# A change to a kernel

A Trainium2 kernel in Tile. Each change is traced through the code before it is run; then its result is given, and at the end why.

## The inputs

From the reference program:

~~~python
D_MODEL = 1024
BATCH = 1
SEQ = 512
DEPTH = 1
MIX_WIDTH = D_MODEL
NSA_WIDTH = MIX_WIDTH // 2
NSA_HEAD_DIM = 64
NSA_HEADS = NSA_WIDTH // NSA_HEAD_DIM
NSA_KV_HEADS = 2
NSA_GROUP = NSA_HEADS // NSA_KV_HEADS
NSA_KV_WIDTH = NSA_KV_HEADS * NSA_HEAD_DIM
CMP_STRIDE = 16
CMP_BLOCK = 2 * CMP_STRIDE
CMP_HIDDEN = 4 * NSA_HEAD_DIM
SEL_BLOCK = 64
N_SELECT = 16
WINDOW = 512
Q_BLOCK = 128
FORCED_SCORE = 1.0e4
MLSTM_WIDTH = MIX_WIDTH - NSA_WIDTH
MLSTM_HEADS = 4
MLSTM_V_DIM = MLSTM_WIDTH // MLSTM_HEADS
MLSTM_QK_DIM = MLSTM_V_DIM // 2
MLSTM_QK_WIDTH = MLSTM_HEADS * MLSTM_QK_DIM
MLSTM_CHUNK = 64
CONV_WIDTH = 4
REL_BUCKETS = 32
REL_MAX_DISTANCE = 128
MEM_TOKENS = 256
XATTN_HEADS = 4
XATTN_HEAD_DIM = D_MODEL // XATTN_HEADS
D_FF = -(-8 * D_MODEL // (3 * 256)) * 256
NORM_EPS = 1e-6
NEG_INF = -1.0e30
IN_WIDTH = sum(IN_SIZES)
IN_OFFSETS = tuple(int(o) for o in np.cumsum(IN_SIZES)[:-1])
kernel_name = 'hymba_nsa_mlstm_hybrid_layer'
~~~

The reference program's inputs, by name, type and shape:

~~~text
x: float32 [1, 512, 1024]
mem: float32 [1, 256, 1024]
rel_bias: float32 [8, 32]
mix_norm_pre: float32 [1, 1024]
w_in: float32 [1, 1024, 2848]
cmp_pos_k: float32 [1, 32, 64]
cmp_pos_v: float32 [1, 32, 64]
cmp_w1_k: float32 [1, 2048, 256]
cmp_w2_k: float32 [1, 256, 64]
cmp_w1_v: float32 [1, 2048, 256]
cmp_w2_v: float32 [1, 256, 64]
conv_w: float32 [1, 4, 512]
conv_b: float32 [1, 512]
mlstm_gate_bias: float32 [1, 2, 4]
mlstm_norm: float32 [1, 512]
w_out: float32 [1, 1024, 1024]
mix_norm_post: float32 [1, 1024]
xattn_norm_pre: float32 [1, 1024]
mem_norm: float32 [1, 1024]
w_xq: float32 [1, 1024, 1024]
w_xkv: float32 [1, 1024, 2048]
w_xo: float32 [1, 1024, 1024]
xattn_norm_post: float32 [1, 1024]
ffn_norm_pre: float32 [1, 1024]
w_gate_up: float32 [1, 1024, 5632]
w_down: float32 [1, 2816, 1024]
ffn_norm_post: float32 [1, 1024]
~~~

## The kernel

This version passes the check below. Parts that the changes do not touch are left out, as marked.

~~~python
import math
from contextlib import ExitStack
import concourse.bass as bass
import concourse.tile as tile
from concourse import mybir
from concourse._compat import with_exitstack
F32 = mybir.dt.float32
F32R = mybir.dt.float32r
AF = mybir.ActivationFunctionType
OP = mybir.AluOpType
AX = mybir.AxisListType
P = 128
S = 512
D = 1024
NT = S // P
KT = D // P
HD = 64
NH = 8
M = 256
FF = 2816
EPS = 1e-6
BIG = 1.0e30
DBG = None
# ... lines 24 to 40 left out
def hybrid_layer(ctx, tc, a, out):
    nc = tc.nc
    ENT = ctx.enter_context
    cst = ENT(tc.tile_pool(name="cst", bufs=1))
    rp = ENT(tc.tile_pool(name="rp", bufs=2))
    wp = ENT(tc.tile_pool(name="wp", bufs=4))
    tp = ENT(tc.tile_pool(name="tp", bufs=4))
    sl = ENT(tc.tile_pool(name="sl", bufs=6))
    yp = ENT(tc.tile_pool(name="yp", bufs=16))
    gp = ENT(tc.tile_pool(name="gp", bufs=24))
    sm = ENT(tc.tile_pool(name="sm", bufs=1))
    dr = ENT(tc.tile_pool(name="dr", bufs=1, space=bass.MemoryType.DRAM))
    psum = tc.tile_pool(name="psA", bufs=1, space=bass.MemoryType.PSUM, reuse_waits="tile")
    ps = psum.__enter__()
    BUFS = {"sc": 3, "tr": 2, "pv": 1, "d": 2}
    POOLPRE = False
    XP = 400
    AP = 400
    MP = 400
    x, mem = a["x"][0], a["mem"][0]
    def dbg(name, ap):
        if DBG is not None:
            DBG(nc, name, ap)
    def bank(tag, name=None):
        return ps.tile([P, 512], F32, tag=tag, name=name or "bk_" + tag, bufs=BUFS[tag])
    def slot(shape, dt=F32, name="slot"):
        return sl.tile(shape, dt, tag="S", name=name)
    def gran(shape=(P, 512), dt=F32, name="gran"):
        return gp.tile(list(shape), dt, tag="G", name=name)
    def ygran(shape=(P, 512), dt=F32, name="y"):
        return yp.tile(list(shape), dt, tag="Y", name=name)
    def sgran(shape=(P, 512), dt=F32, name="s"):
        return gp.tile(list(shape), dt, tag="s", name=name, bufs=7)
    def w4(shape, dt=F32, name="w4"):
        return wp.tile(shape, dt, tag="W", name=name)
    def x4(shape, dt=F32, name="x4"):
        return tp.tile(shape, dt, tag="T", name=name)
    def rawt(shape, name="raw"):
        return rp.tile(shape, F32, tag="raw", name=name)
    def small(shape, name, bufs=2):
        return sm.tile(shape, F32, tag=name, name=name, bufs=bufs)
    def split(hi, lo, src, eng=None, scale=None):
        if scale is None:
            nc.scalar.activation(hi, src, AF.Copy)
            (eng or nc.vector).tensor_tensor(lo, src, hi.bitcast(F32), op=OP.subtract)
        else:
            nc.scalar.activation(hi, src, AF.Copy, scale=scale)
            nc.vector.scalar_tensor_tensor(lo, src, scale, hi.bitcast(F32), op0=OP.mult, op1=OP.subtract)
    def kview(w):
        return w.rearrange("(k p) c -> p k c", p=P)
    w_in = a["w_in"][0]
    wv = kview(w_in)
    cc = cst.tile([P, 257], F32, name="cc")
    nc.scalar.dma_start(cc[:, 0:128], a["consts"][:, 0:128])
    ident, cmask, rowmask = cc[:, 0:128], cc[:, 128:256], cc[:, 256:257]
    mhalf = cst.tile([P, 8], F32, name="mhalf")
    nc.vector.memset(mhalf, -0.5)
    def gain_bc(ap):
        g = [sgran(name="gain") for _ in range(2)]
        for n in range(2):
            nc.scalar.dma_start(g[n], ap[:, 512 * n:512 * n + 512].to_broadcast([P, 512]))
        return g
    class Big:
        def __init__(self, name="hT"):
            self.h = [slot([P, 4, 512], F32R, name=name + "h") for _ in range(2)]
            self.l = [slot([P, 4, 512], F32R, name=name + "l") for _ in range(2)]
        def hi(self, k, c0=0, c1=512):
            return self.h[k // 4][:, k % 4, c0:c1]
        def lo(self, k, c0=0, c1=512):
            return self.l[k // 4][:, k % 4, c0:c1]
        def store(self, g, c0, c1, src):
            split(self.h[g][:, :, c0:c1], self.l[g][:, :, c0:c1], src)
    class Fine:
        def __init__(self, name, n=512, take=None):
            self.name, self.n, self.t, self.take = name, n, {}, take or gran
        def get(self, k):
            if k not in self.t:
                if self.n == 512:
                    self.t[k] = tuple(self.take((P, 512), F32R, name=self.name + q) for q in "hl")
                else:
                    g = gran((P, 2, self.n), F32R, name=self.name)
                    self.t[k] = (g[:, 0, :], g[:, 1, :])
            return self.t[k]
        def hi(self, k, c0=0, c1=None):
            return self.get(k)[0][:, c0:c1 or self.n]
        def lo(self, k, c0=0, c1=None):
            return self.get(k)[1][:, c0:c1 or self.n]
    def rstd_of(ss, n, scale=None):
        e = small([P, n], "rs_e", 4)
        if scale is None:
            nc.vector.tensor_scalar(e, ss, EPS, None, op0=OP.add)
        else:
            nc.vector.tensor_scalar(e, ss, scale, EPS, op0=OP.mult, op1=OP.add)
        r = small([P, n], "rs_r", 4)
        nc.gpsimd.tensor_tensor(r, e, mhalf[:, 0:n], op=OP.pow)
        return r
    def prenorm(xi, i, gain, H, tag="tr"):
        ss = small([P, 1], "ss", 4)
        xn = x4([P, D], name="xn")
        nc.scalar.activation(xn, xi, AF.Square, scale=1.0 / 32.0, accum_out=ss)
        r = rstd_of(ss, 1)
        for g in range(2):
            c = slice(512 * g, 512 * g + 512)
            eng = nc.gpsimd if g == 1 and POOLPRE else nc.vector
            eng.scalar_tensor_tensor(xn[:, c], xi[:, c], r, gain[g], op0=OP.mult, op1=OP.mult)
            b = bank(tag, "bk_pn")
            for k in range(4):
                kk = 4 * g + k
                nc.tensor.transpose(b[:, 128 * k:128 * k + 128], xn[:, 128 * kk:128 * kk + 128], ident)
            b3 = b.rearrange("p (k t) -> p k t", k=4)
            H.store(g, 128 * i, 128 * i + 128, b3)
    def square_sum(ss, src, junk):
        nc.scalar.activation(junk, src, AF.Square, scale=1.0 / 32.0, accum_out=ss)
    def post_first(b, gain):
        t = gran(name="yo")
        ss = small([P, 1], "ss0", 4)
        square_sum(ss, b, t)
        nc.vector.tensor_scalar(ss, ss, EPS, None, op0=OP.add)
        nc.vector.tensor_tensor(t, b, gain[0], op=OP.mult)
        return t, ss
    def post_second(first, b, gain, xi, xo):
        t0, ss0 = first
        t1 = gran(name="yo")
        junk = x4([P, 512], name="pn")
        ss = small([P, 1], "ss1", 4)
        square_sum(ss, b, junk)
        nc.vector.tensor_tensor(t1, b, gain[1], op=OP.mult)
        e = small([P, 1], "rs_e", 4)
        nc.gpsimd.tensor_tensor(e, ss, ss0, op=OP.add)
        r = small([P, 1], "rs_r", 4)
        nc.gpsimd.tensor_tensor(r, e, mhalf[:, 0:1], op=OP.pow)
        for n, t in enumerate((t0, t1)):
            c = slice(512 * n, 512 * n + 512)
            nc.vector.scalar_tensor_tensor(xo[:, c], t, r, xi[:, c], op0=OP.mult, op1=OP.add)
    def mm3(o, wh, wl, xh, xl, start, stop):
        nc.tensor.matmul(o, lhsT=wl, rhs=xh, start=start, stop=False)
        nc.tensor.matmul(o, lhsT=wh, rhs=xl, start=False, stop=False)
        nc.tensor.matmul(o, lhsT=wh, rhs=xh, start=False, stop=stop)
    def dense_T(*args, **kw):
        for _ in dense_tiles(*args, **kw):
            pass
    def dense_tiles(w, c0, nt, X, evac, n=512, tag="d", eng=None):
        raw = rawt([P, KT, 128 * nt])
        if isinstance(c0, int):
            nc.sync.dma_start(raw, kview(w)[:, :, c0:c0 + 128 * nt])
        else:
            for j, c in enumerate(c0):
                nc.sync.dma_start(raw[:, :, 128 * j:128 * j + 128], kview(w)[:, :, c:c + 128])
        for j in range(nt):
            hi, lo = w4([P, KT, P], F32R, name="whi"), w4([P, KT, P], F32R, name="wlo")
            split(hi, lo, raw[:, :, 128 * j:128 * j + 128], eng)
            b = bank(tag, "bk_dT")
            for k in range(KT):
                mm3(b[:, 0:n], hi[:, k], lo[:, k], X.hi(k), X.lo(k), k == 0, k == KT - 1)
            evac(j, b)
            yield
    def dense_N(*args, **kw):
        for _ in dense_steps(*args, **kw):
            pass
    def dense_steps(w, c0, X, nt, evac, tag="d"):
        banks = [bank(tag, "bk_dN") for _ in range(nt)]
        for g in range(2):
            raw = rawt([P, 4, 512])
            nc.sync.dma_start(raw, kview(w)[:, 4 * g:4 * g + 4, c0:c0 + 512])
            for q in range(2):
                hi, lo = w4([P, 2, 512], F32R, name="whi"), w4([P, 2, 512], F32R, name="wlo")
                split(hi, lo, raw[:, 2 * q:2 * q + 2, :])
                if 2 * g + q:
# ... lines 209 to 213 left out
                        mm3(banks[i], X.hi(kk, *t), X.lo(kk, *t), hi[:, k], lo[:, k], kk == 0, kk == KT - 1)
        for i in range(nt):
            evac(i, banks[i])
    def hold(w, c0):
        W = []
        for g in range(2):
            raw = rawt([P, 4, 512])
            nc.sync.dma_start(raw, kview(w)[:, 4 * g:4 * g + 4, c0:c0 + 512])
            for k in range(4):
                W.append((gran((P, 512), F32R, name="whi"), gran((P, 512), F32R, name="wlo")))
                split(*W[-1], raw[:, k, :])
        return W
    def dense_R(W, X, nt, evac, tag="d"):
        for i in range(nt):
            b = bank(tag, "bk_dR")
            t = (128 * i, 128 * i + 128)
            for k in range(KT):
                mm3(b, X.hi(k, *t), X.lo(k, *t), *W[k], k == 0, k == KT - 1)
            evac(i, b)
    H = Big()
    g_row = sgran((1, 2, 256), name="g_row")
    g_row2 = sgran((1, 2, 256), name="g_row")
    ones = cst.tile([1, P], F32, name="ones")
    nc.vector.memset(ones, 1.0)
    g_in = []
    for n, g in enumerate((g_row, g_row2)):
        nc.scalar.dma_start(g.rearrange("o a b -> o (a b)"), a["mix_norm_pre"][:, 512 * n:512 * n + 512])
        b = bank("tr", "bk_g")
        nc.tensor.matmul(b, lhsT=ones, rhs=g.rearrange("o a b -> o (a b)"), start=True, stop=True)
        t = sgran(name="gain")
        nc.vector.tensor_copy(t, b)
        g_in.append(t)
    gb = cst.tile([P, 8], F32, name="gb")
    nc.scalar.dma_start(gb, a["mlstm_gate_bias"][0].rearrange("(o i) h -> o (i h)", o=1).to_broadcast([P, 8]))
    gt_all = cst.tile([P, NT, 24], F32, name="gt_all")
    gl = cst.tile([P, NT, 8], F32, name="gl")
    vst = [gran((P, 4, P), F32R, name="vst") for _ in range(NT)]
    mvx = []
    wa, wm = [], []
    xin = [None] * NT
    def load_x(i):
        if i % 2 == 0:
            xin[i] = slot([P, 2, D], name="xin")
            xin[i + 1] = xin[i][:, 1, :]
            xin[i] = xin[i][:, 0, :]
        nc.sync.dma_start(xin[i], x[128 * i:128 * i + 128, :])
    def load_a(g):
        raw = rawt([P, 4, 288])
        k = slice(4 * g, 4 * g + 4)
        nc.sync.dma_start(raw[:, :, 0:128], wv[:, k, 896:1024])
        nc.sync.dma_start(raw[:, :, 128:280], wv[:, k, 1152:1304])
        nc.sync.dma_start(raw[:, :, 280:288], wv[:, k, 2328:2336])
        for k in range(4):
            hi, lo = gran((P, 288), F32R, name="wah"), gran((P, 288), F32R, name="wal")
            split(hi, lo, raw[:, k, :])
            wa.append((hi, lo))
    def load_m(g):
        raw = rawt([P, 4, 512])
        nc.sync.dma_start(raw, wv[:, 4 * g:4 * g + 4, 1816:2328])
        for k in range(4):
            hi, lo = ygran((P, 512), F32R, name="wmh"), ygran((P, 512), F32R, name="wml")
            split(hi, lo, raw[:, k, :])
            wm.append((hi, lo))
    load_x(0)
    load_a(0)
# ... lines 279 to 286 left out
    rbT = cst.tile([33, NH], F32, name="rbT")
    nc.vector.memset(rbT, 1.0)
    with nc.allow_non_contiguous_dma(reason="256 numbers"):
        nc.scalar.dma_start(rbT[0:32, :], a["rel_bias"].rearrange("h b -> b h"))
    fb = w4([8, 384], name="fb")
# ... lines 292 to 294 left out
    fd = dr.tile([P, NH, 384], F32, name="fd")
# ... lines 296 to 299 left out
    def load_bias(h):
        nB[h] = ygran(name="nB")
        nc.sync.dma_start(nB[h][:, 256:512], bass.AP(tensor=fd.tensor, offset=fd.offset + 127 + 384 * h,
                                                       ap=[[NH * 384 - 1, P], [1, 256]]))
        nc.gpsimd.tensor_copy(nB[h][:, 0:256], nB[h][:, 256:257].to_broadcast([P, 256]))
    for i in range(NT):
        prenorm(xin[i], i, g_in, H)
    nc.scalar.dma_start(cc[:, 128:257], a["consts"][:, 128:257])
    for i in range(NT):
# ... lines 309 to 319 left out
        if i % 2 == 0:
            mvx.append(slot([P, 2, 4, 258], F32R, name="mvx"))
            nc.gpsimd.memset(mvx[-1][:, :, :, 256:258].bitcast(F32), 1.0)
        m = mvx[-1][:, i % 2]
        split(m[:, :, 0:128], m[:, :, 128:256], b.rearrange("p (h d) -> p h d", h=4))
# ... lines 325 to 332 left out
    nc.scalar.activation(e_, e_, AF.Exp, scale=-1.0)
    nc.vector.tensor_scalar(z_, e_, 2.0, None, op0=OP.add)
    nc.vector.reciprocal(z_, z_)
    nc.vector.tensor_tensor(z_, e_, z_, op=OP.mult)
    nc.vector.tensor_tensor(z2, z_, z_, op=OP.mult)
    nc.vector.tensor_scalar(p_, z2, 1.0 / 17.0, None, op0=OP.mult)
    for c in range(7, 0, -1):
        nc.vector.scalar_tensor_tensor(p_, p_, 1.0 / (2 * c + 1), z2, op0=OP.add, op1=OP.mult)
    nc.vector.scalar_tensor_tensor(p_, p_, 1.0, z_, op0=OP.add, op1=OP.mult)
    nc.vector.tensor_scalar(e_, f_, 0.0, None, op0=OP.min)
    nc.vector.scalar_tensor_tensor(f_, p_, -2.0, e_, op0=OP.mult, op1=OP.add)
    ir, lr, mr, br_ = (gran((4, 512), name="rows") for c in range(4))
    for c, dst in ((0, ir), (4, lr)):
        b = bank("tr", "bk_rows")
# ... lines 347 to 359 left out
    rd = dr.tile([4, 512], F32, name="rd")
# ... lines 361 to 364 left out
    ub = cst.tile([P, 14, 4], F32, name="ub")
    bu = bank("tr", "bk_bu")
    gap = small([4, NT, NT], "gap", 1)
    for j in range(NT):
        for i in range(j, NT):
# ... lines 370 to 372 left out
            if i > j:
                if i == j + 1:
                    nc.vector.tensor_copy(gap[:, j, i:i + 1], tot[:, j:j + 1])
                else:
                    nc.vector.tensor_tensor(gap[:, j, i:i + 1], gap[:, j, i - 1:i], tot[:, i - 1:i], op=OP.add)
                t = small([4, P], "ug")
                nc.vector.tensor_scalar(t, src, gap[:, j, i:i + 1], None, op0=OP.add)
                src = t
            nc.tensor.transpose(bu[:, c:c + 4], src, ident[0:4, 0:4])
# ... lines 382 to 384 left out
    pcT = cst.tile([P, NT, P], F32, name="pcT")
    def compressed(kv, i):
# ... lines 387 to 394 left out
        pc = small([P, n, 32], "pc")
        nc.gpsimd.memset(pc, 0.0)
        x0 = 384 - 128 * i + 31
        for h in range(n):
# ... lines 399 to 404 left out
        sc = small([P, n, 1], "sc")
        nc.vector.tensor_reduce(sc, v, axis=AX.X, op=OP.add)
# ... lines 407 to 409 left out
        if i == 0:
            nc.vector.tensor_scalar(cf, cf, rowmask, None, op0=OP.mult)
        nc.vector.tensor_tensor(v, v, cf.to_broadcast([P, n, nv]), op=OP.mult)
        b = bank("tr", "bk_pcT")
        nc.tensor.transpose(b[:, 0:128], pc.rearrange("p h c -> p (h c)"), ident)
        nc.scalar.activation(pcT[:, i], b[:, 0:128], AF.Copy)
    cw = cst.tile([P, 4, 4], F32, name="cw")
    cb = cst.tile([P, 4], F32, name="cb")
    hn = cst.tile([P, 4], F32, name="hn")
    with nc.allow_non_contiguous_dma(reason="a few numbers per channel"):
        for c in range(4):
            nc.scalar.dma_start(cw[:, c, :], a["conv_w"][0][:, 128 * c:128 * c + 128].rearrange("w p -> p w"))
        nc.scalar.dma_start(cb, a["conv_b"][0].rearrange("(c p) -> p c", p=P))
        nc.scalar.dma_start(hn, a["mlstm_norm"][0].rearrange("(c p) -> p c", p=P))
    nc.vector.tensor_scalar(hn, hn, 0.5, None, op0=OP.mult)
    zc, sg = {}, {}
    def ev_conv(base):
        def f(j, b):
            c = base + j
            u = gran(name="u")
            y = zc[c] = gran(name="zc")
            nc.scalar.activation(u, b, AF.Copy)
            nc.vector.tensor_scalar(y, u, cw[:, c, 3:4], cb[:, c:c + 1], op0=OP.mult, op1=OP.add)
            for w in range(3):
                d = 3 - w
                nc.vector.scalar_tensor_tensor(y[:, d:512], u[:, 0:512 - d], cw[:, c, w:w + 1], y[:, d:512],
                                               op0=OP.mult, op1=OP.add)
            nc.scalar.activation(u, y, AF.Tanh, scale=0.5)
            nc.vector.scalar_tensor_tensor(y, u, 1.0, y, op0=OP.add, op1=OP.mult)
        return f
    def ev_mo(base):
        def f(j, b):
            c = base + j
            sg[c] = gran(name="sg")
            nc.scalar.activation(sg[c], b, AF.Tanh, scale=0.5)
            nc.vector.tensor_scalar(sg[c], sg[c], 1.0, hn[:, c:c + 1], op0=OP.add, op1=OP.mult)
        return f
    t0s, wid = [0, 128, 256, 256], [512, 384, 256, 256]
    km, ym = {}, {}
    def mlstm_scores(h):
        o = h % 2
        qm = gran((P, 512), F32R, name="qm")
        r = slice(64 * o, 64 * o + 64)
        kA = gran((P, 512), F32R, name="kmA")
        stack_q(zc[h // 2][r], qm, 64 * o, 0.5)
        dup(kA, zc[2 + h // 2][r], 0.0625)
        if o == 0:
            km["B"] = gran((P, 512), F32R, name="kmB")
        kB = km["B"]
        nc.vector.scalar_tensor_tensor(kB[r], zc[2 + h // 2][r], 0.0625, kA[r].bitcast(F32), op0=OP.mult, op1=OP.subtract)
        rb = gran(name="rb")
        nc.scalar.dma_start(rb, rd[h:h + 1, :].to_broadcast([P, 512]))
        dg = gran((P, NT, P), name="dg")
        nc.gpsimd.tensor_tensor(dg, rb.rearrange("p (i t) -> p i t", i=NT),
                                cmask.rearrange("p (o t) -> p o t", o=1).to_broadcast([P, NT, P]), op=OP.add)
        sT = []
        for j in range(NT):
            b = bank("sc", "bk_ms")
            n = wid[j]
            c = slice(128 * j, 128 * j + 128)
            nc.tensor.matmul(b[:, 0:n], lhsT=kA[:, c], rhs=qm[:, t0s[j]:512], start=True, stop=False)
            nc.tensor.matmul(b[:, 0:n], lhsT=kB[r, c], rhs=qm[r, t0s[j]:512], start=False, stop=True)
            W = sgran(name="W")
            if j == 3:
                nc.gpsimd.memset(W[:, 0:128], 0.0)
            for i in range(j, NT):
                src = dg[:, j, :] if i == j else rb[:, 128 * i:128 * i + 128]
                c = 128 * i - t0s[j]
                nc.scalar.activation(W[:, c:c + 128], src, AF.Exp, bias=ub[:, idx[i, j], h:h + 1])
            nc.vector.tensor_tensor(W[:, 0:n], W[:, 0:n], b[:, 0:n], op=OP.mult)
            if n > 256:
                hl = [ygran((P, 512), F32R, name="s" + q)[:, 0:n] for q in "hl"]
            else:
                hl = ygran((P, 2, 256), F32R, name="sT")
                hl = [hl[:, q, :] for q in range(2)]
            split(*hl, W[:, 0:n], nc.gpsimd)
            sT.append(hl)
        return sT
    def mlstm_out(h, sT):
        hnat = gran((P, NT, P), name="hnat")
        ss = small([P, NT], "mss")
        for i in range(NT):
            b = bank("tr", "bk_mn")
            for j in range(i + 1):
                c = 128 * i - t0s[j]
                for q in range(2):
                    nc.tensor.matmul(b[:, 0:258], lhsT=sT[j][q][:, c:c + 128], rhs=mvx[j // 2][:, j % 2, h, :],
                                     start=j == 0 and q == 0, stop=j == i and q == 1)
            dn = small([P, 1], "dn", 4)
            nc.vector.scalar_tensor_tensor(dn, b[:, 256:257], -1.0, ub[:, 10 + i, h:h + 1], op0=OP.mult, op1=OP.max)
            nc.vector.tensor_tensor(dn, b[:, 256:257], dn, op=OP.max)
            nc.vector.reciprocal(dn, dn)
            t1 = small([P, P], "mt1")
            nc.scalar.activation(t1, b[:, 128:256], AF.Copy, scale=dn)
            nc.vector.scalar_tensor_tensor(hnat[:, i, :], b[:, 0:128], dn, t1, op0=OP.mult, op1=OP.add)
            nc.scalar.activation(t1, hnat[:, i, :], AF.Square, accum_out=ss[:, i:i + 1])
        r = rstd_of(ss, NT, 1.0 / 128.0)
        b = bank("pv", "bk_mt")
        for i in range(NT):
            nc.vector.tensor_scalar(hnat[:, i, :], hnat[:, i, :], r[:, i:i + 1], None, op0=OP.mult)
            nc.tensor.transpose(b[:, 128 * i:128 * i + 128], hnat[:, i, :], ident)
        ym[h] = gran(name="ym")
        nc.vector.tensor_tensor(ym[h], b, sg[h], op=OP.mult)
    posT = {}
    for n in ("k", "v"):
        pt = small([16, P], "pt", 1)
        nc.scalar.dma_start(pt, a["cmp_pos_" + n][0].rearrange("(j r) d -> j (r d)", r=2))
        b = bank("tr", "bk_pos")
        nc.tensor.transpose(b[:, 0:16], pt, ident[0:16, 0:16])
        posT[n] = cst.tile([P, 16], F32, name="posT" + n)
        nc.vector.tensor_copy(posT[n], b[:, 0:16])
    Xb = {}
    def ev_kcvc(j, b):
        n = "kv"[j]
        Xb[n] = [gran((P, 8, 64), name="Xb") for _ in range(2)]
        for X in Xb[n]:
            nc.gpsimd.memset(X, 0.0)
        for kv in range(2):
            for r in range(2):
# ... lines 529 to 535 left out
    def dup(A, src, s=1.0):
        for r in (0, 64):
            nc.scalar.activation(A[r:r + 64], src, AF.Copy, scale=s)
    def stack_q(src, dst, hi, scale):
        lo = 64 - hi
        nc.scalar.activation(dst[hi:hi + 64], src, AF.Copy, scale=scale)
        nc.vector.scalar_tensor_tensor(dst[lo:lo + 64], src, scale, dst[hi:hi + 64].bitcast(F32),
                                       op0=OP.mult, op1=OP.subtract)
    kst = {}
    def ev_k(br):
        def f(j, b):
            A = [ygran((P, 512), F32R, name="kA") for kv in range(2)]
            B = ygran((P, 512), F32R, name="kB")
            for kv in range(2):
                dup(A[kv], b[64 * kv:64 * kv + 64, :])
            for kv in range(2):
                r = slice(64 * kv, 64 * kv + 64)
                nc.vector.tensor_tensor(B[r], b[r, :], A[kv][r].bitcast(F32), op=OP.subtract)
            kst[br] = (A, B)
        return f
    qst = {}
    def ev_q(base):
        def f(j, b):
            for o in range(2):
                t = gran((P, 512), F32R, name="qst")
                h = base + 2 * j + o
                stack_q(b[64 * o:64 * o + 64, :], t, 64 * (h // 4), -0.125)
                qst[h] = t
        return f
    kcmp = cst.tile([P, 64], F32, name="kcmp")
    vz = cst.tile([P, 2, 4, 64], F32, name="vz")
    nc.gpsimd.memset(vz, 0.0)
    hb, w1r = {}, {}
    def comp_load(n, g):
        w1r[n, g] = [ygran((P, 2, 256), name="w1") for _ in range(4)]
        for q in range(4):
            k = 8 * g + 2 * q
            nc.sync.dma_start(w1r[n, g][q], kview(a["cmp_w1_" + n][0])[:, k:k + 2, :])
    def comp_mm(n, g):
        if g == 0:
            hb[n] = [bank("sc", "bk_hb") for _ in range(2)]
        for k in range(8):
            kk = 8 * g + k
            for c in range(2):
                nc.tensor.matmul(hb[n][c][:, 0:64], lhsT=w1r[n, g][k // 2][:, k % 2, 128 * c:128 * c + 128], rhs=Xb[n][g][:, k, :],
                                 start=kk == 0, stop=kk == 15)
    def comp_out(n):
        hid = small([P, 2, 64], "hid", 1)
        th = small([P, 2, 64], "th", 1)
        for c in range(2):
            nc.scalar.activation(th[:, c, :], hb[n][c][:, 0:64], AF.Tanh, scale=0.5)
            nc.vector.scalar_tensor_tensor(hid[:, c, :], th[:, c, :], 1.0, hb[n][c][:, 0:64], op0=OP.add, op1=OP.mult)
        w2 = small([P, 2, 2, 64], "w2")
        for q in range(2 if n == "k" else 1):
            nc.scalar.dma_start(w2[:, :, q, :], a["cmp_w2_" + n][0].rearrange("(c p) d -> p c d", p=P))
        b = bank("pv", "bk_cmp")
        if n == "k":
            for c in range(2):
                nc.tensor.matmul(b[:, 0:64], lhsT=w2[:, c].rearrange("p q d -> p (q d)"), rhs=hid[:, c, :],
                                 start=c == 0, stop=c == 1)
            nc.scalar.activation(kcmp, b[:, 0:64], AF.Copy, scale=0.5)
        else:
            hid4 = gran((P, 4, P), name="hid4")
            nc.vector.tensor_copy(hid4.rearrange("p v (g b) -> p v g b", g=4),
                                  hid.rearrange("p c (v o b) -> p (c v) o b", v=2, o=1).to_broadcast([P, 4, 4, 32]))
            for kv in range(2):
                for c in range(2):
                    nc.tensor.matmul(b[:, 64 * kv:64 * kv + 64], lhsT=hid4[:, 2 * c + kv, :],
                                     rhs=w2[:, c, 0, :], start=c == 0, stop=c == 1)
                for g in range(4):
                    nc.scalar.activation(vz[32 * g:32 * g + 32, kv, g, :], b[32 * g:32 * g + 32, 64 * kv:64 * kv + 64],
                                         AF.Copy, scale=0.5)
    class Mem:
        def __init__(self):
            self.t = [[gran((P, 2, M), F32R, name="mem" + q) for q in "hl"] for _ in range(4)]
        def hi(self, k, c0=0, c1=M):
            return self.t[k // 2][0][:, k % 2, c0:c1]
        def lo(self, k, c0=0, c1=M):
            return self.t[k // 2][1][:, k % 2, c0:c1]
        def store(self, g, c0, c1, src):
            for q in range(2):
                split(*(t[:, :, c0:c1] for t in self.t[2 * g + q]), src[:, 2 * q:2 * q + 2, :])
    w_xkv = a["w_xkv"][0]
    Kx = Fine("Kx", M)
    Vx = {}
    def ev_kx(base):
        def f(j, b):
            split(Kx.hi(base + j), Kx.lo(base + j), b[:, 0:M])
        return f
    def ev_vx(c):
        def f(i, b):
            Vx[i, c] = (gran((P, 512), F32R, name="Vh"), gran((P, 512), F32R, name="Vl"))
            split(*Vx[i, c], b)
        return f
    def mem_norm():
        g_mem = gain_bc(a["mem_norm"])
        G = Mem()
        mi = rawt([P, 2, D])
        nc.sync.dma_start(mi, mem.rearrange("(i p) c -> p i c", p=P))
        for i in range(2):
            prenorm(mi[:, i, :], i, g_mem, G)
        return G
    Y = Fine("yT", take=ygran)
    yr = {}
    def scores(kv, i, pr):
        n = 128 * (i + 1)
        nn = max(n, 256)
        sums = small([P, 2, 2], "sums", 3)
        pt = {}
        for br in range(2):
            for hh in range(2):
# ... lines 647 to 650 left out
                A, B = kst[br]
                nc.tensor.matmul(b[:, 0:nn], lhsT=qst[h][:, t], rhs=A[kv][:, 0:nn], start=True, stop=False)
                nc.tensor.matmul(b[:, 0:nn], lhsT=qst[h][r, t], rhs=B[r, 0:nn], start=False, stop=True)
                s = sgran()
                mx = small([P, 1], "mx", 6)
                nc.vector.tensor_tensor_reduce(out=s[:, 0:n], in0=b[:, 0:n], in1=nB[h][:, 384 - 128 * i:384 - 128 * i + n],
# ... lines 657 to 663 left out
        for br in range(2):
            for hh in range(2):
                s = pt[br, hh]
                c = cf[:, br, hh:hh + 1]
                if (br, hh) == (1, 0):
                    nc.scalar.activation(s[:, 0:n], s[:, 0:n], AF.Copy, scale=c)
                else:
                    eng = nc.gpsimd if (br, hh) == (1, 1) else nc.vector
                    eng.tensor_scalar(s[:, 0:n], s[:, 0:n], c, None, op0=OP.mult)
        return pt
    def values(kv, i, pr, pt):
        m = i + 1
        pTs = []
        rows = [(br, hh) for br in range(2) for hh in range(2)]
        per = {1: 2, 2: 2}.get(m, 1)
        for r0 in range(0, 4, per):
            br, hh = rows[r0]
            if hh == 0:
                pTs.append([x4([P, m, 2, P], F32R, name="pT" + q) for q in "hl"])
            b = bank("tr")
            for z in range(per):
                for j in range(m):
                    nc.tensor.transpose(b[:, 128 * (m * z + j):128 * (m * z + j) + 128],
                                        pt[br, hh + z][:, 128 * j:128 * j + 128], ident)
            b3 = b[:, 0:128 * m * per].rearrange("p (h j t) -> p j h t", h=per, j=m)
            split(*(t[:, :, hh:hh + per, :] for t in pTs[br]), b3)
        b = bank("pv")
        o = b[:, 0:256].rearrange("p (h t) -> p h t", h=2)
        mms = [(br, j, q) for br in range(2) for j in range(m) for q in range(2)]
        for br, j, q in mms:
            nc.tensor.matmul(o, lhsT=vst[j][:, 2 * br + kv, :], rhs=pTs[br][q][:, j],
                             start=(br, j, q) == mms[0], stop=(br, j, q) == mms[-1])
            if (br, j, q) == mms[0]:
                for hh in range(2):
                    nc.tensor.matmul(o[0:64, hh, :], lhsT=vz[:, kv, 2 * pr + hh, :], rhs=pcT[:, i, :],
                                     start=False, stop=False)
        t1 = small([64, 256], "t1")
        nc.scalar.activation(t1, b[64:128, 0:256], AF.Copy)
        kt = 2 * kv + pr
        if i == 0:
            yr[kt] = gran(name="yr")
        for hh in range(2):
            nc.vector.tensor_tensor(yr[kt][64 * hh:64 * hh + 64, 128 * i:128 * i + 128],
                                    b[0:64, 128 * hh:128 * hh + 128], t1[:, 128 * hh:128 * hh + 128], op=OP.add)
        if i == NT - 1:
            split(Y.hi(kt), Y.lo(kt), yr[kt], nc.gpsimd)
    def run(tiles, n=99):
        for _ in range(n):
            if next(tiles, run) is run:
                break
    def prio():
        return tc.high_priority(offset=AP)
    def out_of(h):
        with prio():
            mlstm_out(h, sT[h])
    def scores_of(h):
        with prio():
            sT[h] = mlstm_scores(h)
    def conv_pair(c):
        return dense_tiles(w_in, (1304 + 128 * c, 1560 + 128 * c), 2, H, lambda j, b: ev_conv(2 * j)(c, b))
    sT = {}
    run(conv_pair(0))
    run(dense_tiles(w_in, 2336, 2, H, ev_mo(0)))
    scores_of(0)
    run(conv_pair(1))
    out_of(0)
    scores_of(1)
    run(dense_tiles(w_in, 2336 + 256, 2, H, ev_mo(2)))
    out_of(1)
    scores_of(2)
    run(dense_tiles(w_in, 512, 2, H, ev_kcvc))
    out_of(2)
    scores_of(3)
    for c0, nt, ev, n, g in ((768, 1, ev_k(0), "k", 0), (1024, 1, ev_k(1), "k", 1),
                             (0, 2, ev_q(0), "v", 0), (256, 2, ev_q(4), "v", 1)):
        tiles = dense_tiles(w_in, c0, nt, H, ev)
        run(tiles, 1)
        comp_load(n, g)
        run(tiles)
        comp_mm(n, g)
        if n == "k" and g == 0:
            out_of(3)
        if g:
            comp_out(n)
    for h in range(NH):
        load_bias(h)
    Ym = [slot([P, 4, 512], F32R, name="ym" + q) for q in "hl"]
    for h in range(4):
        Y.t[4 + h] = tuple(t[:, h, :] for t in Ym)
        split(*Y.t[4 + h], ym[h], nc.gpsimd)
    with prio():
        G = mem_norm()
    kx = (t for c in range(4) for t in dense_tiles(w_xkv, 256 * c, 2, G, ev_kx(2 * c), n=M, eng=nc.gpsimd))
    units = [(kv, i, pr) for kv in range(2) for i in range(NT) for pr in range(2)]
    prev = None
    for n, u in enumerate(units):
        with prio():
            if u[2] == 0:
                compressed(u[0], u[1])
            pt = scores(*u)
            if prev:
                values(*prev[0], prev[1])
        prev = (u, pt)
        if n % 2:
            run(kx, 1)
    values(*prev[0], prev[1])
    run(kx)
    psum.__exit__(None, None, None)
    psum = tc.tile_pool(name="psB", bufs=1, space=bass.MemoryType.PSUM, reuse_waits="tile")
    ps = psum.__enter__()
    BUFS.clear()
    BUFS.update({"b": 4, "tr": 2, "d": 2})
    g_post = gain_bc(a["mix_norm_post"])
    g_pre = gain_bc(a["xattn_norm_pre"])
    x1 = [slot([P, 2, D], name="x1") for _ in range(2)]
    for i in range(2):
        nc.scalar.dma_start(x1[i], x[256 * i:256 * i + 256, :].rearrange("(i p) c -> p i c", p=P))
    def res(i):
        return x1[i // 2][:, i % 2, :]
    w_out = a["w_out"][0]
    first = {}
    def ev_first(gain):
        def f(i, b):
            first[i] = post_first(b, gain)
        return f
    H2 = Big()
    def ev_second(i, b):
        post_second(first[i], b, g_post, res(i), res(i))
        prenorm(res(i), i, g_pre, H2)
    dense_N(w_out, 0, Y, NT, ev_first(g_post), "b")
    dense_N(w_out, 512, Y, NT, ev_second, "b")
    for c in range(2):
        dense_N(w_xkv, D + 512 * c, G, 2, ev_vx(c))
    Qx, Ox = Fine("Qx", take=ygran), Fine("Ox", take=ygran)
    def ev_qx(base):
        def f(j, b):
            split(Qx.hi(base + j), Qx.lo(base + j), b, scale=-0.0625)
        return f
    def xhead(h, tag="b"):
        pT = [x4([P, 2, 512], F32R, name="xpT" + q) for q in "hl"]
        for i2 in range(2):
            b = bank(tag, "bk_xs")
            for z in range(2):
                t = (256 * i2 + 128 * z, 256 * i2 + 128 * z + 128)
                o = b[:, 256 * z:256 * z + 256]
                for d in range(2):
                    mm3(o, Qx.hi(2 * h + d, *t), Qx.lo(2 * h + d, *t), Kx.hi(2 * h + d), Kx.lo(2 * h + d), d == 0, d == 1)
            mn = small([P, 2], "xmn", 3)
            nc.vector.tensor_reduce(mn, b.rearrange("p (z m) -> p z m", z=2), axis=AX.X, op=OP.min)
            s = sgran((P, 2, M), name="xs")
            su = small([P, 2], "xsu", 3)
            for z in range(2):
# ... lines 816 to 820 left out
            for z in range(2):
                nc.vector.tensor_scalar(s[:, z, :], s[:, z, :], rc[:, z:z + 1], None, op0=OP.mult)
                for mt in range(2):
                    c = 256 * mt + 128 * z
# ... lines 825 to 836 left out
    for h in range(3):
        dense_T(w_xq, 256 * h + 256, 2, H2, ev_qx(2 * h + 2))
        if h == 2:
            w_second = hold(w_xo, 512)
        with tc.high_priority(offset=XP):
            xhead(h)
    g_post2 = gain_bc(a["xattn_norm_post"])
    g_pre2 = gain_bc(a["ffn_norm_pre"])
    xo_first = dense_steps(w_xo, 0, Ox, NT, ev_first(g_post2), "b")
    for _ in range(3):
        next(xo_first)
    with tc.high_priority(offset=XP):
        xhead(3, "d")
    for _ in xo_first:
        pass
    H3 = Big()
    def ev_second2(i, b):
        post_second(first[i], b, g_post2, res(i), res(i))
        prenorm(res(i), i, g_pre2, H3)
    dense_R(w_second, Ox, NT, ev_second2, "b")
    NF = FF // P
    Gf = Fine("gT")
    for k in range(8):
        Gf.t[k] = tuple(ygran((P, 512), F32R, name="gT" + q) for q in "hl")
    for k in range(2):
        gs = x4([P, 2, 512], F32R, name="gT")
        Gf.t[NF - 2 + k] = (gs[:, 0, :], gs[:, 1, :])
    w_gu = a["w_gate_up"][0]
    def halves():
        W, bs = [], []
        for u in range(2):
            raw = rawt([P, KT, 256])
            nc.sync.dma_start(raw, kview(w_gu)[:, :, FF * u:FF * u + 256])
            for j in range(2):
                c = slice(128 * j, 128 * j + 128)
                if u == 0:
                    hl = [w4([P, KT, P], F32R, name="whi") for _ in range(2)]
                    split(*hl, raw[:, :, c])
                    W.append([[t[:, k] for k in range(KT)] for t in hl])
                else:
                    hl = [[gran((P, 4, P), F32R, name="whi") for _ in range(2)] for _ in range(2)]
                    for g in range(2):
                        split(hl[0][g], hl[1][g], raw[:, 4 * g:4 * g + 4, c])
                    W.append([[t[k // 4][:, k % 4] for k in range(KT)] for t in hl])
                bs.append(bank("b", "bk_dT"))
        for h in range(2):
            t = (256 * h, 256 * h + 256)
# ... lines 884 to 887 left out
    for f in range(NF // 2):
        sil = {}
        def kg(j, b):
            sil[j] = sgran(name="sil")
            nc.scalar.activation(sil[j], b, AF.Silu)
        def ku(j, b):
            t = sil[j]
            nc.vector.tensor_tensor(t, t, b, op=OP.mult)
            k = 2 * f + j
            split(Gf.hi(k), Gf.lo(k), t, nc.gpsimd)
        if f == 0:
            bs = halves()
# ... lines 900 to 905 left out
        dense_T(w_gu, FF + 256 * f, 2, H3, ku, tag="b")
    g_post3 = gain_bc(a["ffn_norm_post"])
    wd = kview(a["w_down"][0])
    psum.__exit__(None, None, None)
    ps = ENT(tc.tile_pool(name="psC", bufs=1, space=bass.MemoryType.PSUM, reuse_waits="tile"))
    BUFS["f"] = 8
    bk = [[bank("f", "bk_ff") for _ in range(2)] for _ in range(NT)]
    LAST = 6
    tail = []
    for g in range(NF // 2):
        raw = rawt([P, 2, D])
        nc.sync.dma_start(raw, wd[:, 2 * g:2 * g + 2, :])
        for q in range(2):
            k = 2 * g + q
            if NF - LAST <= k < NF - 2:
                w2 = slot([P, 2, D], F32R, name="wd")
                hi, lo = w2[:, 0, :], w2[:, 1, :]
            else:
                hi, lo = w4([P, D], F32R, name="whi"), w4([P, D], F32R, name="wlo")
            split(hi, lo, raw[:, q, :])
            if k >= NF - LAST:
                tail.append((k, hi, lo))
                continue
            for i in range(NT):
                t = (128 * i, 128 * i + 128)
                for n in range(2):
                    c = slice(512 * n, 512 * n + 512)
                    mm3(bk[i][n], Gf.hi(k, *t), Gf.lo(k, *t), hi[:, c], lo[:, c], k == 0, False)
    for i in range(NT):
        t = (128 * i, 128 * i + 128)
# ... lines 936 to 944 left out
_INS = ['x', 'mem', 'rel_bias', 'mix_norm_pre', 'w_in', 'cmp_pos_k', 'cmp_pos_v', 'cmp_w1_k', 'cmp_w2_k', 'cmp_w1_v',
        'cmp_w2_v', 'conv_w', 'conv_b', 'mlstm_gate_bias', 'mlstm_norm', 'w_out', 'mix_norm_post', 'xattn_norm_pre',
        'mem_norm', 'w_xq', 'w_xkv', 'w_xo', 'xattn_norm_post', 'ffn_norm_pre', 'w_gate_up', 'w_down', 'ffn_norm_post']
def build(inputs):
    import numpy as np
    import concourse.bacc as bacc
    nc = bacc.Bacc("TRN2", target_bir_lowering=False, num_devices=1)
    arrays, args = {}, {}
    for name in _INS + ["consts"]:
        v = np.ascontiguousarray(inputs[name] if name != "consts" else host_constants())
        arrays[f"in_{name}_dram"] = v
        args[name] = nc.dram_tensor(f"in_{name}_dram", v.shape, mybir.dt.from_np(v.dtype), kind="ExternalInput").ap()
    o = nc.dram_tensor("out_0_dram", (1, S, D), F32, kind="ExternalOutput").ap()
    with tile.TileContext(nc, schedule_with_timeline_sim=True) as tc:
        hybrid_layer(tc, args, o)
    return nc, arrays
def kernel(**inputs):
    from concourse.bass_utils import run_bass_kernel_spmd
    nc, arrays = build(inputs)
    r = run_bass_kernel_spmd(nc, [arrays], core_ids=[0])
    return r.results[0]["out_0_dram"]
~~~

## The check

Each version is built for the chip and then run in the instruction-level simulator with its race detector on. The run must end, and the outputs must be finite and agree with the reference within bounds. A version can fail by a data race, a semaphore race, a deadlock, NaN or inf, wrong values, a read of memory that it has not written, or a refusal by the build. The simulator fills memory that was never written with NaN and refuses most reads of bytes that still belong to an earlier tile. Tile gives a tile its slot at its first write; tiles of one tag take their slots in the order in which the code first writes them, while other ready work may be reordered; a deadlock over slots is found when the kernel is built.

## Change 1, to the kernel above

~~~diff
--- before.py
+++ after.py
@@ -47,7 +47,7 @@
     tp = ENT(tc.tile_pool(name="tp", bufs=4))
     sl = ENT(tc.tile_pool(name="sl", bufs=6))
     yp = ENT(tc.tile_pool(name="yp", bufs=16))
-    gp = ENT(tc.tile_pool(name="gp", bufs=24))
+    gp = ENT(tc.tile_pool(name="gp", bufs=17))
     sm = ENT(tc.tile_pool(name="sm", bufs=1))
     dr = ENT(tc.tile_pool(name="dr", bufs=1, space=bass.MemoryType.DRAM))
     psum = tc.tile_pool(name="psA", bufs=1, space=bass.MemoryType.PSUM, reuse_waits="tile")
@@ -67,6 +67,8 @@
         return sl.tile(shape, dt, tag="S", name=name)
     def gran(shape=(P, 512), dt=F32, name="gran"):
         return gp.tile(list(shape), dt, tag="G", name=name)
+    def mgran(shape=(P, 512), dt=F32, name="m"):
+        return gp.tile(list(shape), dt, tag="m", name=name, bufs=8)
     def ygran(shape=(P, 512), dt=F32, name="y"):
         return yp.tile(list(shape), dt, tag="Y", name=name)
     def sgran(shape=(P, 512), dt=F32, name="s"):
@@ -95,8 +97,8 @@
     ident, cmask, rowmask = cc[:, 0:128], cc[:, 128:256], cc[:, 256:257]
     mhalf = cst.tile([P, 8], F32, name="mhalf")
     nc.vector.memset(mhalf, -0.5)
-    def gain_bc(ap):
-        g = [sgran(name="gain") for _ in range(2)]
+    def gain_bc(ap, take=None):
+        g = [(take or sgran)(name="gain") for _ in range(2)]
         for n in range(2):
             nc.scalar.dma_start(g[n], ap[:, 512 * n:512 * n + 512].to_broadcast([P, 512]))
         return g
@@ -118,7 +120,7 @@
                 if self.n == 512:
                     self.t[k] = tuple(self.take((P, 512), F32R, name=self.name + q) for q in "hl")
                 else:
-                    g = gran((P, 2, self.n), F32R, name=self.name)
+                    g = self.take((P, 2, self.n), F32R, name=self.name)
                     self.t[k] = (g[:, 0, :], g[:, 1, :])
             return self.t[k]
         def hi(self, k, c0=0, c1=None):
@@ -220,7 +222,8 @@
             raw = rawt([P, 4, 512])
             nc.sync.dma_start(raw, kview(w)[:, 4 * g:4 * g + 4, c0:c0 + 512])
             for k in range(4):
-                W.append((gran((P, 512), F32R, name="whi"), gran((P, 512), F32R, name="wlo")))
+                take = mgran if g else gran
+                W.append((take((P, 512), F32R, name="whi"), take((P, 512), F32R, name="wlo")))
                 split(*W[-1], raw[:, k, :])
         return W
     def dense_R(W, X, nt, evac, tag="d"):
@@ -264,7 +267,7 @@
         nc.sync.dma_start(raw[:, :, 128:280], wv[:, k, 1152:1304])
         nc.sync.dma_start(raw[:, :, 280:288], wv[:, k, 2328:2336])
         for k in range(4):
-            hi, lo = gran((P, 288), F32R, name="wah"), gran((P, 288), F32R, name="wal")
+            hi, lo = gran((P, 288), F32R, name="wah"), mgran((P, 288), F32R, name="wal")
             split(hi, lo, raw[:, k, :])
             wa.append((hi, lo))
     def load_m(g):
@@ -448,18 +451,18 @@
     km, ym = {}, {}
     def mlstm_scores(h):
         o = h % 2
-        qm = gran((P, 512), F32R, name="qm")
+        qm = mgran((P, 512), F32R, name="qm")
         r = slice(64 * o, 64 * o + 64)
-        kA = gran((P, 512), F32R, name="kmA")
+        kA = mgran((P, 512), F32R, name="kmA")
         stack_q(zc[h // 2][r], qm, 64 * o, 0.5)
         dup(kA, zc[2 + h // 2][r], 0.0625)
         if o == 0:
-            km["B"] = gran((P, 512), F32R, name="kmB")
+            km["B"] = mgran((P, 512), F32R, name="kmB")
         kB = km["B"]
         nc.vector.scalar_tensor_tensor(kB[r], zc[2 + h // 2][r], 0.0625, kA[r].bitcast(F32), op0=OP.mult, op1=OP.subtract)
-        rb = gran(name="rb")
+        rb = mgran(name="rb")
         nc.scalar.dma_start(rb, rd[h:h + 1, :].to_broadcast([P, 512]))
-        dg = gran((P, NT, P), name="dg")
+        dg = mgran((P, NT, P), name="dg")
         nc.gpsimd.tensor_tensor(dg, rb.rearrange("p (i t) -> p i t", i=NT),
                                 cmask.rearrange("p (o t) -> p o t", o=1).to_broadcast([P, NT, P]), op=OP.add)
         sT = []
@@ -486,7 +489,7 @@
             sT.append(hl)
         return sT
     def mlstm_out(h, sT):
-        hnat = gran((P, NT, P), name="hnat")
+        hnat = mgran((P, NT, P), name="hnat")
         ss = small([P, NT], "mss")
         for i in range(NT):
             b = bank("tr", "bk_mn")
@@ -508,7 +511,9 @@
         for i in range(NT):
             nc.vector.tensor_scalar(hnat[:, i, :], hnat[:, i, :], r[:, i:i + 1], None, op0=OP.mult)
             nc.tensor.transpose(b[:, 128 * i:128 * i + 128], hnat[:, i, :], ident)
-        ym[h] = gran(name="ym")
+        if h % 2 == 0:
+            ym[h] = x4([P, 2, 512], name="ym")
+            ym[h], ym[h + 1] = (ym[h][:, q, :] for q in range(2))
         nc.vector.tensor_tensor(ym[h], b, sg[h], op=OP.mult)
     posT = {}
     for n in ("k", "v"):
@@ -580,12 +585,12 @@
                 nc.tensor.matmul(hb[n][c][:, 0:64], lhsT=w1r[n, g][k // 2][:, k % 2, 128 * c:128 * c + 128], rhs=Xb[n][g][:, k, :],
                                  start=kk == 0, stop=kk == 15)
     def comp_out(n):
-        hid = small([P, 2, 64], "hid", 1)
-        th = small([P, 2, 64], "th", 1)
+        ht = sgran((P, 2, 2, 64), name="hid")
+        hid, th = ht[:, 0], ht[:, 1]
         for c in range(2):
             nc.scalar.activation(th[:, c, :], hb[n][c][:, 0:64], AF.Tanh, scale=0.5)
             nc.vector.scalar_tensor_tensor(hid[:, c, :], th[:, c, :], 1.0, hb[n][c][:, 0:64], op0=OP.add, op1=OP.mult)
-        w2 = small([P, 2, 2, 64], "w2")
+        w2 = small([P, 2, 2, 64], "w2", 1)
         for q in range(2 if n == "k" else 1):
             nc.scalar.dma_start(w2[:, :, q, :], a["cmp_w2_" + n][0].rearrange("(c p) d -> p c d", p=P))
         b = bank("pv", "bk_cmp")
@@ -616,7 +621,7 @@
             for q in range(2):
                 split(*(t[:, :, c0:c1] for t in self.t[2 * g + q]), src[:, 2 * q:2 * q + 2, :])
     w_xkv = a["w_xkv"][0]
-    Kx = Fine("Kx", M)
+    Kx = Fine("Kx", M, mgran)
     Vx = {}
     def ev_kx(base):
         def f(j, b):
@@ -628,12 +633,12 @@
             split(*Vx[i, c], b)
         return f
     def mem_norm():
-        g_mem = gain_bc(a["mem_norm"])
+        g_mem = gain_bc(a["mem_norm"], mgran)
         G = Mem()
         mi = rawt([P, 2, D])
         nc.sync.dma_start(mi, mem.rearrange("(i p) c -> p i c", p=P))
         for i in range(2):
-            prenorm(mi[:, i, :], i, g_mem, G)
+            prenorm(mi[:, i, :], i, g_mem, G, "d")
         return G
     Y = Fine("yT", take=ygran)
     yr = {}
@@ -726,18 +731,17 @@
     run(dense_tiles(w_in, 2336, 2, H, ev_mo(0)))
     scores_of(0)
     run(conv_pair(1))
+    scores_of(1)
     out_of(0)
-    scores_of(1)
     run(dense_tiles(w_in, 2336 + 256, 2, H, ev_mo(2)))
+    scores_of(2)
     out_of(1)
-    scores_of(2)
     run(dense_tiles(w_in, 512, 2, H, ev_kcvc))
+    scores_of(3)
     out_of(2)
-    scores_of(3)
     for c0, nt, ev, n, g in ((768, 1, ev_k(0), "k", 0), (1024, 1, ev_k(1), "k", 1),
-                             (0, 2, ev_q(0), "v", 0), (256, 2, ev_q(4), "v", 1)):
+                             (0, 1, ev_q(0), "v", 0), (128, 1, ev_q(2), "v", 1)):
         tiles = dense_tiles(w_in, c0, nt, H, ev)
-        run(tiles, 1)
         comp_load(n, g)
         run(tiles)
         comp_mm(n, g)
@@ -751,9 +755,7 @@
     for h in range(4):
         Y.t[4 + h] = tuple(t[:, h, :] for t in Ym)
         split(*Y.t[4 + h], ym[h], nc.gpsimd)
-    with prio():
-        G = mem_norm()
-    kx = (t for c in range(4) for t in dense_tiles(w_xkv, 256 * c, 2, G, ev_kx(2 * c), n=M, eng=nc.gpsimd))
+    fill = dense_tiles(w_in, 256, 2, H, ev_q(4), eng=nc.gpsimd)
     units = [(kv, i, pr) for kv in range(2) for i in range(NT) for pr in range(2)]
     prev = None
     for n, u in enumerate(units):
@@ -764,10 +766,15 @@
             if prev:
                 values(*prev[0], prev[1])
         prev = (u, pt)
-        if n % 2:
-            run(kx, 1)
+        if n in (1, 3) or n > 6:
+            run(fill, 1)
+        if n == 5:
+            run(fill)
+            with prio():
+                G = mem_norm()
+            fill = (t for c in range(4) for t in dense_tiles(w_xkv, 256 * c, 2, G, ev_kx(2 * c), n=M, eng=nc.gpsimd))
     values(*prev[0], prev[1])
-    run(kx)
+    run(fill)
     psum.__exit__(None, None, None)
     psum = tc.tile_pool(name="psB", bufs=1, space=bass.MemoryType.PSUM, reuse_waits="tile")
     ps = psum.__enter__()
@@ -856,6 +863,8 @@
     dense_R(w_second, Ox, NT, ev_second2, "b")
     NF = FF // P
     Gf = Fine("gT")
+    for k in range(16, 20):
+        Gf.t[k] = tuple(mgran((P, 512), F32R, name="gT" + q) for q in "hl")
     for k in range(8):
         Gf.t[k] = tuple(ygran((P, 512), F32R, name="gT" + q) for q in "hl")
     for k in range(2):
~~~

### Trace

1. The hunks in order.
- Pool `gp`: tag `G` goes from 24 to 17 slots of 2 KiB.
- New `mgran`: tag `m`, 8 slots of 2 KiB in `gp`.
- `gain_bc` and the narrow `Fine` branch take an allocator.
- `hold`: the second half of the weights goes to `m`. `load_a`: `wal` goes to `m`.
- `mlstm_scores`: qm, kmA, kmB, rb and dg go to `m`. `mlstm_out`: hnat goes to `m`, and ym becomes one `T` tile per head pair.
- `comp_out`: hid and th share one `s` tile; `w2` has one buffer.
- `Kx` and `g_mem` move to `m`; the memory prenorm uses PSUM tag `d`.
- `scores_of(h+1)` precedes `out_of(h)`.
- The q projections for heads 0-3 stay in the loop; heads 4-7 become `fill` inside the unit loop, and `mem_norm` moves to n == 5.
- `Gf.t[16..19]` go to `m`.

2. Does the space still fit? `gp` goes from 24 to 25 slots besides `s`, so +2048 bytes. `hid` and `th` give back 2 × 512 bytes, and `w2` gives back one buffer of 2·2·64·4 = 1024. The net is 0, so space closes.

3. `ym[h], ym[h + 1] = (ym[h][:, q, :] for q in range(2))`: unpacking draws both items before either name is stored, so both come from the whole tile. Each half is written by its own `tensor_tensor(ym[h], b, sg[h])` before `split(*Y.t[4 + h], ym[h], nc.gpsimd)`. Two `T` slots of 4 are held until those splits, and no values unit precedes them in the code. The slots return before the units need four.

4. MLSTM reorder: do the `Y` tiles fit? A head's sT takes 2 + 2 + 1 + 1 = 6. With two heads open, that is 12 of 16. In the first loop trip `comp_load` adds 4 and `ev_k` adds 3; head 2 is released by the earlier `out_of(2)`, giving 6 + 4 + 3 = 13. In `m`, a head's tiles are released by its own scores, hnat by its own output. No cycle arises here.

5. `comp_out`: is hid written before it is read? `hid[:, c, :]` is written by the vector instruction for both c before the matmuls or the `hid4` copy. The rearrange merges c (step 64) with v (step 32, count 2), as one regular step of 32. For "v" only `w2[:, :, 0, :]` is filled and only `w2[:, c, 0, :]` is read. With one buffer, the second load waits for the "k" matmuls, which depend on nothing later.

6. q columns: `(0, 1, ev_q(0))` gives heads 0, 1; `(128, 1, ev_q(2))` gives 2, 3; `fill` from column 256 with base 4 gives 4, 5 at n = 1 and 6, 7 at n = 3. kv = 1 begins at n = 8, so the writers come first. The `H` slots stay held longer: H 4 + Ym 2 = 6 of 6 in `S`. Ym takes the mvx slots after `out_of(3)`, and x1 comes only after the units. GpSimd's new subtraction has SBUF operands (raw, hi, lo), which is legal; the Trainium skill's PSUM page bars only PSUM from that engine.

7. `G` at n == 5. Live are vst 4, qst 8 (heads 0-7), and yr[0], yr[1], first written at n = 1 and n = 2 through `yr[kt] = gran(name="yr")`. That is 14 of 17, with 3 free. `Mem()` holds 4 × 2 = 8 tiles, all first written in prenorm of i = 0. Five must wait for a release. Heads 0-3 are last read by scores at n = 6 and n = 7, and yr[0] is released by its split in `values(0,3,0)`, emitted at n = 7. Can those proceed while prenorm stalls? Prenorm holds both `d` banks and at most one `T` tile, its second xn. Values needs four pT tiles, but the br 0 matmuls can run on the first two and release them. `fill` was drained before, so nobody on that path wants `d`. This stall can clear.

8. `G` for kv = 1. After kv = 0 is done, live are vst 4, qst[4..7] 4 and Mem 8, in total 16. Who ends them? vst is read by `lhsT=vst[j][:, 2 * br + kv, :]` up to the last unit. Mem is read again after the units by `dense_N(w_xkv, D + 512 * c, G, 2, ev_vx(c))`. Heads 4-7 are needed until i = 3, that is n = 14 and 15. `values(1,0,0)` writes yr[2]: 17. `values(1,0,1)` writes yr[3]: 18, against 17 slots. yr[2] leaves only at `i == NT - 1`. Mem is written earlier in code than yr[2] and yr[3], so it gets its slots first.

9. Question: can scores run ahead to n = 14 and release a qst before yr[3] is written? `values(1,0,1)` has its sum in the `pv` bank, and `BUFS` gives `"pv": 1`. That bank is released only after the additions into yr[3], so it stays occupied.
- `values(1,1,0)`: its transposes run and fill the 4 `T` slots, but its matmuls lack a `pv` bank, so the 4 stay taken.
- `values(1,1,1)`: m = 2 gives per = 2, so two `tr` banks take its transposes, and the split into new `T` tiles blocks. Both `tr` banks stay taken.
- Scores (1,2,0) take 4 `s` tiles; (1,2,1) gets 3 of its 4, since `s` has 7. The next release needs the transposes of `values(1,2,0)`, which need `tr`.
So scores at (1,3,0) is never reached, and no head's qst is released. The left-out head of the scores inner loop and the rest of `compressed` cannot add slots to `G`.

10. Does some other release break the circle? Kx is in `m` and its matmuls read Mem without freeing it. hid4 and Xb end before the units. ym is no longer in `G`. The 18 stands: yr[3] waits for qst, qst for scores of i = 3, those for `s`, then `tr`, `T`, `pv`, and `pv` for yr[3].

11. Later hunks. `hold` wants 8 `m` slots while Kx[4..7] is live: the rest come as `xhead(2)` and `xhead(3)` finish, and neither loads raw. In the FFN, `Gf` takes 16 `G` tiles for k = 8..15 and 8 `m` tiles after `hold`'s weights end. Neither closes a cycle in the printed lines.

12. Weighing: data, indices, operands and space all close. The slot count of `G` in the second kv half is 18 for 17 and does not depend on timing, since first writes of one tag follow the code order. The forecast is a slot deadlock found while building, around yr[3]; the residual doubt is only whether a left-out line changes the count.

Verdict before the run: it deadlocks (chance of passing: 9 in 100).

### Result

The version deadlocked.

~~~text
DeadlockException: Deadlock detected!
Tile yr_3018 (needed by I-3019, InstTensorTensor from kernel.py::711) is waiting for a slot of tag 'G' of pool 'gp' (bufs=17); all of that tag's slots are held by memh_2387, memh_2389, memh_2391, memh_2393, meml_2388, meml_2390, meml_2392, meml_2394, qst_2011, qst_2014, qst_2201, qst_2204, vst_110, vst_111, vst_112, vst_113, yr_2898.
Tile bk_pv_3107 (needed by I-3108, InstMatmult from kernel.py::699) is waiting for a slot of tag 'pv' of pool 'psA' (bufs=1); all of that tag's slots are held by bk_pv_3009.
Tile pTh_3216 (needed by I-3223, InstActivation from kernel.py::86) is waiting for a slot of tag 'T' of pool 'tp' (bufs=4); all of that tag's slots are held by pTh_3089, pTh_3098, pTl_3090, pTl_3099.
Tile bk_tr_3319 (needed by I-3320, InstMatmult from kernel.py::691) is waiting for a slot of tag 'tr' of pool 'psA' (bufs=2); all of that tag's slots are held by bk_tr_3218, bk_tr_3227.
Tile s_3306 (needed by I-3308, InstCustomDveAnt from kernel.py::661) is waiting for a slot of tag 's' (without tag= or offset=, a tile's tag is its name) of pool 'gp' (bufs=7); all of that tag's slots are held by s_3184, s_3191, s_3198, s_3205, s_3285, s_3292, s_3299.
Tile bk_sc_3437 (needed by I-3438, InstMatmult from kernel.py::657) is waiting for a slot of tag 'sc' of pool 'psA' (bufs=3); all of that tag's slots are held by bk_sc_3303, bk_sc_3423, bk_sc_3430.
Tile whi_3775 (needed by I-3777, InstActivation from kernel.py::86) is waiting for a slot of tag 'W' of pool 'wp' (bufs=4); all of that tag's slots are held by whi_3717, whi_3745, wlo_3718, wlo_3746.
Tile raw_3913 (needed by I-3914, InstDMACopy from kernel.py::206) is waiting for a slot of tag 'raw' (without tag= or offset=, a tile's tag is its name) of pool 'rp' (bufs=2); all of that tag's slots are held by raw_3773, raw_3855.
If the tiles on a line above must be live at the same time, raise bufs= for their tag or give some of them another tag.
[cut]
~~~

## Trying a fix

Steps 8 to 10 found this: yr_3018 is yr[3], the eighteenth tile for bufs=17, behind eight mem, four qst, four vst and yr_2898; bk_pv_3009 waits on it. `Y` has four slots free there, so yr needs no extra space. The message is cut.

~~~diff
--- before.py
+++ after.py
@@ -707,5 +707,5 @@
         kt = 2 * kv + pr
         if i == 0:
-            yr[kt] = gran(name="yr")
+            yr[kt] = ygran(name="yr")
         for hh in range(2):
             nc.vector.tensor_tensor(yr[kt][64 * hh:64 * hh + 64, 128 * i:128 * i + 128],
~~~

`G` peaks at 16 in the second kv half. In `Y`, 6 kst, 8 nB and 2 yr make 16 in the first half; 4 kst, 4 nB, 4 Y and 2 yr make 14 in the second. Each split follows the last scores of its nB heads in the code. No space is added. The risk is a left-out `Y` tile, or a later deadlock around `hold` or the `Gf` tiles that this one hid. Chance of passing: 82 in 100.

The patched version passed the check.

The run confirms the cure for the check: with yr in `Y`, the `G` cycle is gone, and no later deadlock, such as the one feared around `hold` or `Gf`, appeared; it was not run on a chip. The counts of 16 for `G` and for the first half of `Y`, and of 14 for its second half, hold by the printed lines. All of the change is kept, but `Y` gives up its spare slots in the first half: it is full there, and the `Y.t` splits of that half depend on nB leaving.

## Why change 1 failed

The deciding rule is in the check's own text: first writes of one tag follow the code order, so Mem, coded before yr[3], keeps its slots, and other ready work helps only if it frees a tile of that tag. Before the change, with `bufs=24`, the same 18 tiles and the five Kx tiles then written made 23, so yr[3] had a slot.

On a chip. The build stops while the instructions are being ordered, so no program exists and nothing reaches a chip.

The trace in hindsight. The forecast was right, and by the true cause. Steps 8 and 9 decided it, and the message names the same 17 holders that they count. Its lists of two `tr` banks, four pT tiles and 4 + 3 `s` tiles match step 9. One sentence of step 9 is false: scores at (1,3,0) is reached. The `sc` line shows it holding bk_sc_3423 and bk_sc_3430 and waiting at its third first matmul for bk_sc_3437, because bk_sc_3303 of unit (1,2,1) waits for an `s` slot. Steps 9 and 10 thus leave `sc` out of the chain, but the qst are still not released, so the conclusion stands. Step 4 also passes over kmB, which lives through the scores of the pair's second head; the result does not turn on it. The first run settles step 7's doubt: all eight mem tiles got slots, so the stall at n == 5 cleared. Steps 9 and 10 rested partly on left-out lines of `compressed` and `scores`. Step 11's later stages were not reached in the failing version; the patched version passed through them.

To carry over. When a tag's `bufs` is cut and some users are moved to another tag, count the tiles still live at each phase, including those kept for code after the loop, and follow the tiles that the waiting instruction keeps occupied, here its `pv` bank, to see whether any holder can be released first.
